# A change to a kernel

A Trainium2 kernel in raw Bass. Each change is traced through the code before it is run; then its result is given, and at the end why.

## The inputs

From the reference program:

~~~python
D_MODEL = 2048
BATCH = 1
SEQ = 256
DEPTH = 2
N_MIXERS = 2
N_LAYERS_A = (DEPTH + 1) // 2
N_LAYERS_B = DEPTH // 2
NORM_EPS = 1e-6
PLE_DIM = 256
D_FF = -(-8 * D_MODEL // (3 * 256)) * 256
LRU_WIDTH = D_MODEL
LRU_HEADS = 8
LRU_BLOCK = LRU_WIDTH // LRU_HEADS
CONV_WIDTH = 4
LRU_C = 8.0
SSD_EXPAND = 2
SSD_INNER = SSD_EXPAND * D_MODEL
SSD_HEAD_DIM = 64
SSD_HEADS = SSD_INNER // SSD_HEAD_DIM
SSD_GROUPS = 8
SSD_HEADS_PER_GROUP = SSD_HEADS // SSD_GROUPS
SSD_STATE = 128
SSD_CHUNK = 128
SSD_CONV_DIM = SSD_INNER + 2 * SSD_GROUPS * SSD_STATE
SSD_IN_DIM = SSD_INNER + SSD_CONV_DIM + SSD_HEADS
SSD_NORM_GROUP = SSD_INNER // SSD_GROUPS
kernel_name = "hybrid_rglru_ssd_swiglu_ple"
~~~

The reference program's inputs, by name, type and shape:

~~~text
x: float32 [1, 256, 2048]
p: float32 [2, 1, 256, 256]
norm_mix_g: float32 [2, 2048]
norm_ffn_g: float32 [2, 2048]
norm_ple_g: float32 [2, 2048]
final_norm_g: float32 [2048]
a_w_in: float32 [1, 2048, 4096]
a_conv_w: float32 [1, 4, 2048]
a_conv_b: float32 [1, 2048]
a_w_gate_r: float32 [1, 8, 256, 256]
a_b_gate_r: float32 [1, 8, 256]
a_w_gate_i: float32 [1, 8, 256, 256]
a_b_gate_i: float32 [1, 8, 256]
a_lambda: float32 [1, 2048]
a_w_out: float32 [1, 2048, 2048]
b_w_in: float32 [1, 2048, 10304]
b_conv_w: float32 [1, 4, 6144]
b_conv_b: float32 [1, 6144]
b_dt_bias: float32 [1, 64]
b_a_log: float32 [1, 64]
b_d_skip: float32 [1, 64]
b_norm_g: float32 [1, 4096]
b_w_out: float32 [1, 4096, 2048]
ffn_w_gate: float32 [2, 2048, 5632]
ffn_w_up: float32 [2, 2048, 5632]
ffn_w_down: float32 [2, 5632, 2048]
ple_w_proj: float32 [2, 256, 2048]
ple_w_gate: float32 [2, 2048, 2048]
~~~

## The kernel

This version passes the check below. Parts that the changes do not touch are left out, as marked.

~~~python
from contextlib import ExitStack
import concourse.bass as bass
from concourse import mybir
F32 = mybir.dt.float32
F32R = mybir.dt.float32r
ALU = mybir.AluOpType
ACT = mybir.ActivationFunctionType
P = 128
SEQ = 256
D = 2048
KT = D // P
EPS = 1e-6
ARENA = 11464
FF_TILES = 44
HALF = FF_TILES // 2
LRU_HEADS = 8
GROUPS = 8
HEADS = 64
GROUP_HEADS = HEADS // GROUPS
CHUNK = 128
RING = 4
LEAD = 3
BLOCK = P
PIECE = 8
HEAD_ORDER = (0, 2, 4, 1, 3, 6, 5, 7)
HEAD_DONE = (4, 5, 7, 8)
WARM = 12
LAST_HEAD = {0: (0, 1), 1: (2, 3), 2: (4,), 3: (5,), 4: (6,), 5: (7,)}
WIDE = ("A2", "F1", "F2", "B2")
LAST = ((0, 4), (4, 4), (8, 4), (12, 2), (14, 2))
# ... lines 31 to 38 stand in the diff
def phase_table():
    t = [("A1", 0, 0, 4, [8] * 16, 8), ("A2", 0, 0, 4, [8] * 8, 4)]
    for layer in range(2):
        if layer == 1:
            for half in range(2):
                t.append(("B1", 1, half, 4, [8] * 20, 10))
                t.append(("B2", 1, half, 4, [8] * 8, 4))
        for half in range(2):
            t.append(("F1", layer, half, HALF // 2, [8] * 8, 4))
            t.append(("F2", layer, half, 4, [6, 5, 6, 5] * 4, 4))
        t.append(("PL", layer, 0, 8, [8, 8, 8, 8, 4], 4))
    out, piece, group = [], 0, 0
    for name, layer, half, iters, widths, groups in t:
        out.append(dict(name=name, layer=layer, half=half, iters=iters, widths=widths, groups=groups,
                        piece0=piece, group0=group))
        piece += iters * len(widths)
        group += iters * groups
    return out
class Chain:
    def __init__(self, engine, semaphore):
        self.engine, self.semaphore, self.total = engine, semaphore, 0
        self.begin(0, 0)
    def begin(self, it, per_iteration):
        self.it, self.per, self.n = it, per_iteration, 0
    def mark(self, instruction):
        instruction.then_inc(self.semaphore, 1)
        self.n += 1
        return self.total + self.it * self.per + self.n
    def need(self, value):
        self.engine.wait_ge(self.semaphore, value)
    def link(self, instruction):
        self.need(self.mark(instruction))
    def latest(self):
        return self.total + self.it * self.per + self.n
    def close(self, iterations=1):
        assert self.per in (0, self.n), (self.per, self.n)
        self.total += iterations * self.n
        self.begin(0, 0)
def trunk(nc, t, out):
    with ExitStack() as ctx:
        def sb(name, shape, dt=F32):
            return ctx.enter_context(nc.sbuf_tensor(name, shape, dt))
        def sem(name):
            return ctx.enter_context(nc.semaphore(name))
        h = sb("h", [P, KT, SEQ])
        R = [sb(f"R{i}", [P, 2, HALF, SEQ], F32R) for i in range(2)]
        wraw = sb("wraw", [P, RING, PIECE * BLOCK])
        whi = sb("whi", [P, RING, PIECE * BLOCK], F32R)
        wlo = sb("wlo", [P, RING, PIECE * BLOCK], F32R)
        rinv = sb("rinv", [P, SEQ])
        rinvh = sb("rinvh", [P, SEQ])
        sumsq = sb("sumsq", [P, SEQ])
        square = sb("square", [P, SEQ])
        grms = sb("grms", [P, SEQ])
        ident = sb("ident", [P, P])
        ones = sb("ones", [P, P])
        causal = sb("causal", [P, CHUNK])
        gains = sb("gains", [P, GAINS])
        apar = sb("apar", [P, KT, A_PAR])
        bpar = sb("bpar", [P, GROUPS, B_PAR])
        hpar = sb("hpar", [HEADS, 2])
        spare = sb("spare", [P, 1])
        arena = sb("arena", [P, ARENA])
        used = [0]
        def scratch(n):
# ... lines 104 to 137 left out
        zt = scratch(4 * SEQ).rearrange("p (n t) -> p n t", n=4)
# ... lines 139 to 145 left out
        dt_r, dt_v, dt_cs, dt_one = [zt[0:HEADS, n, :] for n in range(4)]
        dt_dec = xdec[0:HEADS, 0:CHUNK]
        bank = [ctx.enter_context(nc.psum_tensor(f"bank{i}", [P, 512], F32)) for i in range(8)]
# ... lines 149 to 156 left out
        w_hi, w_lo, w_used, bank_free = sem("w_hi"), sem("w_lo"), sem("w_used"), sem("bank_free")
        g_hi, g_lo, g_used = sem("g_hi"), sem("g_lo"), sem("g_used")
        const_done = sem("const_done")
        dve_own, act_own, pool_own = sem("dve_own"), sem("act_own"), sem("pool_own")
# ... lines 161 to 189 left out
        for ph in phases:
            if ph["name"] == "PL":
                ph.update(iters=1, widths=ph["widths"] * 8, groups=ph["groups"] * 8)
            if ph["name"] in PAIRED:
# ... lines 194 to 196 left out
        def steps(engine, ph, body, chain, per):
            chain.close()
            body(0, True)
            chain.close()
            if ph["iters"] > 2:
                with engine.Fori(1, ph["iters"] - 1) as it:
                    chain.begin(it - 1, per)
                    body(it, False)
            if ph["iters"] > 1:
                chain.begin(ph["iters"] - 2, per)
                body(ph["iters"] - 1, False)
                chain.close(ph["iters"] - 1)
# ... lines 209 to 215 left out
        def norm_of(ph):
            return {("A1", 0): 0, ("F1", 0): 1, ("PL", 0): 2, ("B1", 1): 3, ("F1", 1): 4, ("PL", 1): 5}[
                (ph["name"], ph["layer"])] if ph["name"] in ("A1", "F1", "PL", "B1") and ph["half"] == 0 else None
        def next_norm(ph):
            return {("A2", 0, 0): 1, ("F2", 0, 1): 2, ("PL", 0, 0): 3, ("B2", 1, 1): 4, ("F2", 1, 1): 5,
                    ("PL", 1, 0): 6}.get((ph["name"], ph["layer"], ph["half"]))
        u_buf = {("A1", 0): 0, ("F1", 0): 0, ("PL", 0): 0, ("B1", 1): 1, ("F1", 1): 1, ("PL", 1): 1}
        def source(ph):
            name, layer = ph["name"], ph["layer"]
            if name == "A2":
                return 1
            if name == "B2":
                return 0
            if name == "F2":
                return 1 - u_buf[("F1", layer)]
# ... lines 231 to 238 left out
        def _(sp):
# ... lines 240 to 243 left out
            for index, ph in enumerate(phases):
                src, widths, n = t[ph["name"] + str(ph["layer"])], ph["widths"], len(ph["widths"])
                src0 = ph["half"] * (4 if ph["name"] in PAIRED else ph["iters"])
                def body(it, first, ph=ph, src=src, widths=widths, n=n, src0=src0, index=index):
                    at0 = 0
                    for q, w in enumerate(widths):
# ... lines 250 to 257 left out
                        if ph["name"] == "PL":
                            row, at0 = q // 5, P * PIECE * BLOCK * (q % 5)
                        if ph["name"] in PAIRED:
                            row = it * 2 + q // 4 % 2 + src0
                            at0 = P * w * BLOCK * (q // 8 * 4 + q % 4)
                        sp.dma_start(wraw[:, q % RING, 0:w * BLOCK],
                                     src[at(row), at0:at0 + P * w * BLOCK].rearrange("o (p c) -> (o p) c", p=P)
                                     ).then_inc(w_landed[q % RING], 16)
                        at0 += P * w * BLOCK
                        if index == 0 and first and q == 0:
                            load_x(0, 1)
                        if index == 0 and first and q == 0:
                            sp.dma_start(apar[:], t["apar"]).then_inc(apar_in, 16)
                        if index == 0 and first and q == 2:
                            load_x(2, 3)
                        if index == 0 and first and q == 3:
                            for dst, part in ((bpar, "bpar"), (hpar, "hpar")):
                                sp.dma_start(dst[:], t[part]).then_inc(params_in, 16)
                        if ph["name"] == "A1" and q % 8 == 2:
                            head = it * 2 + q // 8
                            if not (first and q == 2):
                                sp.wait_ge(g_lo, head)
                            sp.dma_start(graw[:, 0:1024], t["gates"][at(head)].rearrange("o p c -> (o p) c")
                                         ).then_inc(g_landed, 16)
                        if ph["name"] == "B1" and q == (13 if first and ph["half"] == 0 else 10):
                            group = it + ph["half"] * 4
                            if first and ph["half"] == 0:
                                sp.wait_ge(cs_out, 16)
                            else:
                                sp.wait_ge(y_mm, group * 2)
                            sp.dma_start(csb, cs_dram[at(group * GROUP_HEADS, GROUP_HEADS), :]
                                         .rearrange("e t -> (e t)").rearrange("(o n) -> o n", o=1)
                                         .broadcast_to([P, GROUP_HEADS * SEQ]).rearrange("p (e t) -> p e t", e=GROUP_HEADS)
                                         ).then_inc(cs_in, 16)
                            if not (first and ph["half"] == 0):
                                sp.wait_ge(y_done_state, group)
                            for e in range(2):
                                sp.dma_start(ebc[64 * e:64 * e + 64],
                                             cs_dram[at(group * GROUP_HEADS, GROUP_HEADS), CHUNK:SEQ]
                                             .rearrange("(j e) t -> e j t", e=2)[e:e + 1].broadcast_to([64, 4, CHUNK])
                                             ).then_inc(eb_in, 16)
                if ph["name"] == "F2" and ph["half"] == 1:
                    if ph["layer"] == 1:
                        sp.wait_ge(p_lo, 1)
                    sp.dma_start(praw, t["pT"][ph["layer"]]).then_inc(p_in, 16)
                if ph["name"] == "F2" and ph["half"] == 1 and ph["layer"] == 0:
                    sp.wait_ge(g_lo, LRU_HEADS)
                    sp.dma_start(graw, t["dtw"]).then_inc(g_landed, 16)
                body(0, True)
                if ph["iters"] > 1:
                    with sp.Fori(1, ph["iters"]) as it:
                        body(it, False)
            for c, (m, n) in enumerate(LAST):
                sp.wait_ge(out_ready, c + 1)
                sp.dma_start(out[:, m:m + n, :], h[:, m:m + n, :]).then_inc(out_done, 16)
            sp.wait_ge(out_done, 16 * len(LAST))
        @block.tensor
        def _(pe):
            def three(dst, hi_w, lo_w, hi_x, lo_x, first, last):
                nc.tensor.matmul(dst, hi_w, hi_x, start=first, stop=False)
                nc.tensor.matmul(dst, hi_w, lo_x, start=False, stop=False)
                return nc.tensor.matmul(dst, lo_w, hi_x, start=False, stop=last)
            def piece(ph, it, q, blocks):
                p = it * len(ph["widths"]) + ph["piece0"] + q
                pe.wait_ge(w_lo, p + 1)
                for b, (before, dst, src, k, first, last) in enumerate(blocks):
# ... lines 324 to 330 stand in the diff
                    nc.tensor.matmul(dst.rearrange("p (s t) -> p s t", s=2), whi[:, q % RING, cols], src[:, :, k, :],
                                     start=first, stop=False)
                    mm = nc.tensor.matmul(dst[:, 0:SEQ], wlo[:, q % RING, cols], src[:, 0, k, :], start=False, stop=last)
                mm.then_inc(w_used, 1)
            def free(ph, it, j):
# ... lines 336 to 342 stand in the diff
                if ph["name"] == "A2":
                    return [(gate_t, LRU_HEADS * 4)]
                last = ph["half"] * 4 + 3
                return [(y_read, last * 4 + 4)] + ([(gvar_done, last + 1)] if PAIRED["B2"][j] == 7 else [])
# ... lines 347 to 353 stand in the diff
                        for j in range(ph["groups"]):
                            for k in range(k0, k0 + KT // 2):
                                before = [free(ph, it, j)] + others_read(ph, it, j) if k == 0 else []
                                if j == 0:
                                    before += operand_ready(k)
                                items.append((before, bank[PAIRED[name][j]][:], src, k, k == 0, k == KT - 1))
                    return items
                for j in range(ph["groups"]):
# ... lines 362 to 374 stand in the diff
                nc.tensor.matmul(bank[7][:, 0:P], ones[:], ones[:], start=True, stop=True)
            mids = 0
            for index, ph in enumerate(phases):
                name, norm = ph["name"], norm_of(ph)
                if name in ("A1", "F1", "PL", "B1"):
                    number = {("A1", 0): 0, ("F1", 0): 1, ("PL", 0): 2, ("B1", 1): 3, ("F1", 1): 4, ("PL", 1): 5}[
                        (name, ph["layer"])]
                    base, tiles, ready = 16 * number, KT, u_ready
                elif name == "A2":
                    base, tiles, ready = 0, KT, y_lo
                elif name == "B2":
                    base, tiles, ready = 16 * ph["half"], KT, yn_lo
                else:
                    base, tiles, ready = mids, HALF, mid_ready
                    mids += HALF
                ahead = {"A1": 1, "A2": KT // 2, "B2": KT // 2}.get(name, tiles - 4)
                def operand_ready(k, base=base, ready=ready, ahead=ahead):
                    if k == 0:
                        return [(ready, base + ahead)]
                    return [(ready, base + k + 1)] if k >= ahead else []
                def decay_products(base=base):
                    pe.wait_ge(g_lo, LRU_HEADS + 2)
                    for k in range(KT):
                        wr = R[1] if k < 8 else R[0]
                        c = slice((k % 8) * 128 % 256, (k % 8) * 128 % 256 + 128)
                        tile = 16 + (k % 8) // 2
                        mm = three(bank[7][:, 0:SEQ], wr[:, 0, tile, c], wr[:, 1, tile, c], R[1][:, 0, k, :],
                                   R[1][:, 1, k, :], k == 0, k == KT - 1)
                    mm.then_inc(dt_mm, 1)
                def decay_columns():
                    pe.wait_ge(cs_done, 1)
                    pe.wait_ge(dec_exp, 1)
                    for c in range(2):
                        nc.tensor.transpose(bank[5][:, c * 64:c * 64 + 64], dt_cs[:, c * CHUNK:(c + 1) * CHUNK],
                                            ident[0:HEADS, 0:HEADS])
                        nc.tensor.transpose(bank[5][:, 128 + c * 64:192 + c * 64], dt_v[:, c * CHUNK:(c + 1) * CHUNK],
                                            ident[0:HEADS, 0:HEADS])
                    nc.tensor.transpose(bank[5][:, 256:320], dt_dec, ident[0:HEADS, 0:HEADS]).then_inc(col_t, 1)
                def body(it, first, ph=ph, name=name, norm=norm, operand_ready=operand_ready):
                    items = matmul_groups(ph, it, operand_ready)
                    if norm == 0 and first:
                        pieces = [items[8 * b:8 * b + 8] for b in HEAD_ORDER]
                        items = [x for part in pieces for x in part] + items[64:]
                    done = 0
                    for q, w in enumerate(ph["widths"]):
                        piece(ph, it, q, items[done:done + w])
                        done += w
                        if norm is not None and first and q == (5 if norm == 0 else 0 if name == "PL" else 1):
                            pe.wait_ge(sumsq_done, sumsq_base(norm + 1))
                            if norm == 0:
                                pe.wait_ge(sumsq2_done, 1)
                                nc.tensor.matmul(bank[6][:, 0:SEQ], ones[:], sumsq2, start=True, stop=False)
                            nc.tensor.matmul(bank[6][:, 0:SEQ], ones[:], sumsq[:], start=norm != 0, stop=True
                                             ).then_inc(stats_done, 1)
                        if name == "B2" and first and q == 3:
                            group_stats(ph["half"] * 4 + 3)
                        if name == "B1" and ph["half"] == 0 and first:
                            if q == 1:
                                decay_products()
                            if q == 9:
                                decay_columns()
                        if name == "A1" and q in ((10, 15) if first else (7, 15)):
                            head = it * 2 + q // 15 if first else it * 2 + q // 8
                            pe.wait_ge(g_lo, head + 1)
# ... lines 439 to 451 left out
                        if name == "B1":
# ... lines 453 to 496 left out
                body(0, True)
                if name in PAIRED:
                    body(1, False)
                if name in PAIRED or name == "PL":
                    continue
                with pe.Fori(1, ph["iters"]) as it:
                    body(it, False)
# ... lines 504 to 508 left out
        def _(act):
# ... lines 510 to 518 left out
            def softexp(n, dst, src):
                act.wait_ge(softexp_in, n)
                nc.scalar.activation(dst, src, ACT.Exp).then_inc(softexp_out, 1)
            def norm(k):
                act.wait_ge(var_done, k + 1)
                nc.scalar.activation(rinv[:], rinvh[:], ACT.Sqrt).then_inc(rinv_done, 1)
# ... lines 525 to 539 left out
            for index, ph in enumerate(phases):
                name, n = ph["name"], len(ph["widths"])
                if name == "PL":
                    gate0 = ph["group0"] + 4
                def split_p_high():
                    act.wait_ge(p_in, 16 * (ph["layer"] + 1))
                    nc.scalar.activation(R[u_buf[("PL", ph["layer"])]][:, 0, 20:22, :],
# ... lines 547 to 551 left out
                def gate_tanh(m):
                    act.wait_ge(bank_free, gate0 + 2 * m + 1)
# ... lines 554 to 584 left out
                def gelu_square(head, hh):
                    act.wait_ge(bank_free, head * 4 + 8)
# ... lines 587 to 608 left out
                def body(it, first, ph=ph, name=name, n=n, index=index):
                    last = isinstance(it, int) and it == ph["iters"] - 1
                    for q in range(n):
# ... lines 612 to 619 left out
                        if name == "PL" and ph["layer"] == 0 and q in (8, 13):
                            split_dt_weights(q // 13)
                        if name == "F2" and ph["half"] == 1 and last and q == 1:
                            split_p_high()
                        if name == "A1" and first and q == 10:
                            act.wait_ge(kk_done, 2)
                        if name in PAIRED and next_norm(ph) is not None and q > 8:
                            j = q - 9
                            k, m = next_norm(ph), it * 8 + j
                            act.wait_ge(bank_free, it * 8 + ph["group0"] + 4 + j + 1)
                            nc.scalar.activation(R[next_u(k)][:, 0, m, :], h[:, m, :], ACT.Copy,
                                                 scale=gains[:, k * KT + m:k * KT + m + 1]).then_inc(uh_done, 1)
                        if name == "A2" and first:
                            for s in LAST_HEAD.get(q, ()):
                                chain_step(LRU_HEADS - 1, 1, s)
                        if name == "B2" and first:
# ... lines 636 to 644 left out
                        if name == "A1":
                            head, hh, s = it * 2 + q // 8, q // 8, q % 8
                            taps_at = {5: 0, 6: 1} if first and q < 8 else {2: 0, 4: 1}
                            if s in taps_at:
                                j = taps_at[s]
                                act.wait_ge(bank_free, it * 8 + ph["group0"] + 4 + hh * 4 + j + 1)
# ... lines 651 to 653 left out
                            if not (first and q < 8):
                                chain_step(head - 1, 1 - hh, {0: 8, 1: 8, 2: 0, 3: 1, 4: 3}.get(s, s) if first else s)
# ... lines 656 to 668 left out
                        if name == "F1":
                            f = it * 2 + ph["layer"] * FF_TILES + ph["half"] * HALF
                            g = it * 4 + ph["group0"] + 4
                            if q in (2, 6):
                                j = q // 4
                                act.wait_ge(bank_free, g + 2 * j + 1)
# ... lines 675 to 680 left out
                        if name == "PL":
# ... lines 682 to 689 left out
                        if name == "B1":
# ... lines 691 to 700 left out
                            if q % 2 == 0 and 2 <= q <= 12:
# ... lines 702 to 704 left out
                                act.wait_ge(bank_free, it * ph["groups"] + ph["group0"] + 4 + nt + 1)
# ... lines 706 to 737 left out
                def z_tanh(it, q, group, group0=ph["group0"]):
                    j = q // 2 - 6
                    act.wait_ge(bank_free, (it - (j == 3)) * 10 + group0 + 4 + q // 2 + 1)
                    nc.scalar.activation(cth[:, j % 2, :], zt[:, j, :], ACT.Tanh).then_inc(z_t, 1)
                def y_square(group):
                    act.wait_ge(yz_done, group * 4 + 4)
                    nc.scalar.activation(ysq, zt, ACT.Square).then_inc(ysq_done, 1)
# ... lines 745 to 747 left out
                def group_hi(group, local):
                    local = local * 4
                    for j in range(4):
                        act.wait_ge(yn_done, group * 4 + j + 1)
                        nc.scalar.activation(R[0][:, 0, at(local + j), :].rearrange("p a t -> p (a t)"), zt[:, j, :], ACT.Copy
                                             ).then_inc(yn_hi, 1)
                steps(act, ph, body, own, 4 if name == "B1" else 0)
# ... lines 755 to 757 left out
        def _(dve):
# ... lines 759 to 797 left out
            def norm(k):
                dve.wait_ge(stats_done, k + 1)
                own.link(V.tensor_scalar(rinvh[:], bank[6][:, 0:SEQ], 1.0 / D, EPS, ALU.mult, ALU.add))
                V.reciprocal(rinvh[:], rinvh[:]).then_inc(var_done, 1)
# ... lines 802 to 804 left out
                own.link(V.tensor_scalar(rinvh[:], rinv[:], 0.5, None, ALU.mult))
            for _ in range(4):
                dve.sem_inc(bank_free, 1)
# ... lines 808 to 859 left out
            for index, ph in enumerate(phases):
                name, n = ph["name"], len(ph["widths"])
                def split_p_low():
                    src = R[u_buf[("PL", ph["layer"])]]
                    dve.wait_ge(p_hi, ph["layer"] + 1)
                    V.tensor_tensor(src[:, 1, 20:22, :], praw.rearrange("p (k t) -> p k t", k=2),
                                    src[:, 0, 20:22, :].bitcast(F32), ALU.subtract).then_inc(p_lo, 1)
                def gated_tile(m, p):
# ... lines 868 to 871 left out
                    V.scalar_tensor_tensor(out=swi_g[:, j, :], in0=swi_t[:, j, :], scalar=1.0,
                                           in1=bank[BANKS4[2 * j + 1]][:, 0:SEQ], op0=ALU.add, op1=ALU.mult
                                           ).then_inc(bank_free, 1)
                    dve.wait_ge(bank_free, g0 + 2 * m + 2)
# ... lines 876 to 880 left out
                if name == "B1" and ph["half"] == 0:
# ... lines 882 to 914 left out
                def fold(number, dst):
                    own.link(V.tensor_reduce(dst, bank[number][:].rearrange("p (s t) -> p t s", s=2), mybir.AxisListType.X, ALU.add))
# ... lines 917 to 951 left out
                def body(it, first, ph=ph, name=name, n=n, index=index):
                    last = isinstance(it, int) and it == ph["iters"] - 1
                    for q in range(n):
# ... lines 955 to 961 left out
                        if name == "PL" and ph["layer"] == 0 and q in (9, 14):
                            split_dt_weights(q // 14)
                        if name == "F2" and ph["half"] == 1 and last and q == 1:
                            split_p_low()
                        if name == "A1" and first:
# ... lines 967 to 972 left out
                        if name == "A2" and first:
                            if q in (0, 6):
                                y_low(LRU_HEADS - 2 + q // 6, q // 6)
                            for s in LAST_HEAD.get(q, ()):
                                chain_step(LRU_HEADS - 1, 1, s)
                        if name == "B2" and first:
# ... lines 979 to 985 left out
                        if name == "A1":
# ... lines 987 to 1001 left out
                            group = ({4: 0, 5: 1, 6: 2, 7: 3} if first and q < 8 else {1: 0, 3: 1, 5: 2, 7: 3}).get(s)
                            if group is not None:
                                dve.wait_ge(w_used, HEAD_DONE[group] if first and q < 8 else p - s + 2 * group + 2)
                                src = BANKS4[group]
                            if group in (0, 1):
# ... lines 1007 to 1009 left out
                                V.tensor_tensor(row, bank[src][:, 0:SEQ], rinv[:], ALU.mult).then_inc(bank_free, 1)
# ... lines 1011 to 1017 left out
                            if group in (2, 3):
# ... lines 1019 to 1021 left out
                                V.tensor_tensor(row, bank[src][:, 0:SEQ], rinv[:], ALU.mult).then_inc(bank_free, 1)
                            if first and q == 8:
                                kk_steps(7)
                        if name in ("A2", "F2", "B2"):
                            per = n // 4
                            if q % per == per - 1 if name == "F2" else q >= 8:
                                j = q // per if name == "F2" else q - 8
# ... lines 1029 to 1031 left out
                                src = bank[PAIRED[name][j] if name in PAIRED else BANKS4[j]]
                                own.link(V.tensor_tensor(row, src[:, 0:SEQ], row, ALU.add))
                                V.tensor_tensor(row, src[:, SEQ:2 * SEQ], row, ALU.add).then_inc(bank_free, 1)
                                if next_norm(ph) is not None:
                                    k = next_norm(ph)
                                    if name in PAIRED and j > 0:
                                        u_low(k, m - 1, m + (k - 1) * KT, next_u(k))
                                    if name not in PAIRED or j == 7:
                                        dve.wait_ge(bank_free, g0 + j + 1)
                                        u_split(k, m, m + (k - 1) * KT + 1, next_u(k))
                        if name == "F1":
                            f = it * 2 + ph["layer"] * FF_TILES + ph["half"] * HALF
                            j = q // 4
                            if q in (1, 5):
                                dve.wait_ge(w_used, p + 1)
                                fold(BANKS4[2 * j], swi_g[:, j, :])
                                V.tensor_tensor(swi_g[:, j, :], swi_g[:, j, :], rinvh[:], ALU.mult).then_inc(bank_free, 1)
                            if q in (3, 7):
                                dve.wait_ge(tanh_done, f + j + 1)
                                own.mark(V.scalar_tensor_tensor(out=swi_g[:, j, :], in0=swi_t[:, j, :], scalar=1.0,
                                                                in1=swi_g[:, j, :], op0=ALU.add, op1=ALU.mult))
                            if q in (3, 7):
                                dve.wait_ge(w_used, p + 1)
                                if not (first and ph["layer"] == 0 and ph["half"] == 0):
                                    dve.wait_ge(mid_ready, f + j - 1)
                                fold(BANKS4[2 * j + 1], swi_u[:, j, :])
                                V.tensor_tensor(swi_u[:, j, :], swi_u[:, j, :], rinv[:], ALU.mult).then_inc(bank_free, 1)
                                dve.wait_ge(bank_free, g0 + 2 * j + 2)
                                own.need(own.latest())
                                V.tensor_tensor(swi_u[:, j, :], swi_g[:, j, :], swi_u[:, j, :], ALU.mult
                                                ).then_inc(mid_done, 1)
                        if name == "PL":
                            if q % 5 == 0 and q:
                                gated_tile(q // 5 * 2 - 1, p - 1)
                            if q % 5 in (1, 4):
                                j = q % 5 // 4
                                dve.wait_ge(w_used, p + 1)
                                V.tensor_tensor(swi_g[:, j, :], bank[BANKS4[2 * j]][:, 0:SEQ], rinvh[:], ALU.mult
                                                ).then_inc(bank_free, 1)
                            if q % 5 == 2:
                                gated_tile(q // 5 * 2, p)
                            if q == n - 1:
                                gated_tile(KT - 1, p)
                        if name == "B1":
                            group = it + ph["half"] * 4
                            very_first = first and ph["half"] == 0
                            if very_first:
                                decay_steps(q)
                            if q == 0 and not first:
                                z_silu(group - 1, 3)
                                group_y(group - 1)
                            if q == 5 and not first:
                                group_var(group - 1)
                            if q == 7 and not first:
                                group_norm(group - 1)
                            if q % 2 == 0 and 2 <= q <= 12:
                                nt = q // 2 - 1
                                dve.wait_ge(tap_done, group * 6 + nt + 1)
                                later_taps(cpad[:, nt % 2], ca[:, nt, :],
                                           lambda k, nt=nt, group=group: flat(bpar[:, at(group), nt * 5 + k:nt * 5 + k + 1]),
                                           conv_done)
                            if q % 2 == 0 and 4 <= q <= 12 or q == 13:
                                nt = (q + 1) // 2 - 2
                                dve.wait_ge(conv_t, group * 6 + nt + 1)
                                V.scalar_tensor_tensor(out=ca[:, nt, :], in0=cth[:, nt % 2, :], scalar=1.0,
# ... lines 1097 to 1103 stand in the diff
                            if q % 2 == 1 and q > 12:
# ... lines 1105 to 1111 stand in the diff
                                dve.wait_ge(ebc_done, group + 1)
                                dve.wait_ge(carry_mm, group + 1)
                                own.mark(V.tensor_tensor(ebc.rearrange("p j t -> p (j t)"), bank[5][:],
                                                         ebc.rearrange("p j t -> p (j t)"), ALU.mult))
                            if q == 14:
                                dve.wait_ge(turned, group + 1)
                                own.mark(V.tensor_tensor(cbm, bank[4][:, 0:256].rearrange("p (c l) -> p c l", c=2),
                                                         causal[:].rearrange("p (c l) -> p c l", c=1)
                                                         .broadcast_to([P, 2, CHUNK]), ALU.mult))
                                own.mark(V.tensor_copy(btok, bank[4][:, 256:384]))
                                def by_head(x):
                                    return x.rearrange("p (e c) -> p e c", e=GROUP_HEADS)
                                def per_head(x):
                                    return x.rearrange("p (e c) -> p e c", c=1).broadcast_to([P, GROUP_HEADS, 64])
                                heads = at(group * GROUP_HEADS, GROUP_HEADS)
                                own.link(V.tensor_tensor(by_head(xtok[:, 0, :]), by_head(bank[5][:]), per_head(dtt[:, 0, heads]),
                                                         ALU.mult))
                                V.tensor_tensor(by_head(xdec), by_head(xtok[:, 0, :]), per_head(wdt[:, heads]),
                                                ALU.mult).then_inc(xdec_done, 1)
                                own.mark(V.tensor_tensor(by_head(xtok[:, 1, :]), by_head(bank[6][:]), per_head(dtt[:, 1, heads]),
                                                         ALU.mult))
                            if q in (15, 17):
                                h0 = 0 if q == 15 else 4
                                dve.wait_ge(exp_done, group * 4 + h0 // 2 + 2)
                                if q == 15:
                                    own.need(own.latest())
                                V.tensor_tensor(csb[:, h0:h0 + 4, :], csb[:, h0:h0 + 4, :],
                                                cbm.rearrange("p c l -> p (c l)").rearrange("p (e n) -> p e n", e=1)
                                                .broadcast_to([P, 4, SEQ]), ALU.mult).then_inc(sc_done, 1)
                def z_silu(group, j):
                    dve.wait_ge(z_t, group * 4 + j + 1)
                    own.mark(V.scalar_tensor_tensor(out=zt[:, j, :], in0=cth[:, j % 2, :], scalar=1.0,
                                                    in1=zt[:, j, :], op0=ALU.add, op1=ALU.mult))
                def group_y(group):
                    dsk = lambda j: flat(bpar[:, at(group), 30 + j:31 + j])
                    dve.wait_ge(y_mm, group * 2 + 2)
                    own.need(own.latest())
                    for j in range(4):
                        src = bank[6 if j < 2 else 4][:, (j % 2) * SEQ:(j % 2 + 1) * SEQ]
                        V.scalar_tensor_tensor(out=ca[:, 2 + j, :], in0=ca[:, 2 + j, :], scalar=dsk(j), in1=src,
                                               op0=ALU.mult, op1=ALU.add).then_inc(y_read, 1)
                    dve.wait_ge(y_read, group * 4 + 4)
                    V.tensor_tensor(ca[:, 2:6, CHUNK:SEQ], ca[:, 2:6, CHUNK:SEQ], ebc, ALU.add).then_inc(y_done_state, 1)
                    dve.wait_ge(y_done_state, group + 1)
                    for j in range(4):
                        V.tensor_tensor(zt[:, j, :], ca[:, 2 + j, :], zt[:, j, :], ALU.mult).then_inc(yz_done, 1)
                def group_var(group):
                    dve.wait_ge(gstat_mm, group + 1)
                    own.link(V.tensor_scalar(grms[:], bank[7][:, 0:SEQ], 1.0 / 512, EPS, ALU.mult, ALU.add))
                    V.reciprocal(grms[:], grms[:]).then_inc(gvar_done, 1)
                def group_norm(group):
                    dve.wait_ge(grinv_done, group + 1)
# ... lines 1164 to 1170 stand in the diff
            norm(6)
            dve.wait_ge(gained, KT)
            for m, n in LAST:
                V.tensor_tensor(h[:, m:m + n, :], gained_h[:, m:m + n, :],
                                rinv[:].rearrange("p (a t) -> p a t", a=1).broadcast_to([P, n, SEQ]), ALU.mult
                                ).then_inc(out_ready, 1)
        @block.gpsimd
        def _(pool):
            G = nc.gpsimd
            own = Chain(pool, pool_own)
            G.memset(ones[:], 1.0).then_inc(const_done, 1)
            own.link(G.memset(ident[:], 0.0))
            own.link(G.memset(causal[:], 1.0))
            G.affine_select(out=ident[:], in_=ident[:], compare_op=ALU.not_equal, fill=1.0, base=0,
                            pattern=[[-1, P]], channel_multiplier=1).then_inc(const_done, 1)
            G.affine_select(out=causal[:], in_=causal[:], compare_op=ALU.is_ge, fill=0.0, base=0,
                            pattern=[[1, CHUNK]], channel_multiplier=-1).then_inc(const_done, 1)
            own.close(1)
            def flat(x):
                return x.rearrange("p a t -> p (a t)")
            def clear(norm):
                if norm:
                    pool.wait_ge(stats_done, norm)
                G.memset(sumsq[:], 0.0).then_inc(sumsq_done, 1)
            def add_square(norm, m):
                pool.wait_ge(sumsq_done, m + sumsq_base(norm) + 1)
                own.link(G.tensor_tensor(square[:], flat(h[:, at(m), :]), flat(h[:, at(m), :]), ALU.mult))
                G.tensor_tensor(sumsq[:], sumsq[:], square[:], ALU.add).then_inc(sumsq_done, 1)
            pool.wait_ge(square8_done[0], 1)
            own.link(G.tensor_tensor(flat_a[:, 0:1024], flat_a[:, 0:1024], flat_a[:, 1024:2048], ALU.add))
            own.link(G.tensor_tensor(flat_a[:, 0:512], flat_a[:, 0:512], flat_a[:, 512:1024], ALU.add))
            G.tensor_tensor(sumsq[:], flat_a[:, 0:256], flat_a[:, 256:512], ALU.add).then_inc(sumsq_done, 1)
            own.close(1)
            for index, ph in enumerate(phases):
                name = ph["name"]
                norm = next_norm(ph)
                if norm is not None:
                    clear(norm)
                if name == "F1":
                    f0 = ph["layer"] * FF_TILES + ph["half"] * HALF
                    dst = R[1 - source(ph)]
                    with pool.Fori(0, ph["iters"]) as it:
                        for j in range(2):
                            pool.wait_ge(mid_hi, it * 2 + f0 + j + 1)
                            G.tensor_tensor(flat(dst[:, 1, at(it * 2 + j), :]), swi_u[:, j, :],
                                            flat(dst[:, 0, at(it * 2 + j), :]).bitcast(F32), ALU.subtract
                                            ).then_inc(mid_ready, 1)
                elif name == "B1":
                    g0 = ph["half"] * 4
                    def y_square(group):
                        pool.wait_ge(ysq_done, group + 1)
                        own.link(G.tensor_tensor(ysq[:, 0:2, :], ysq[:, 0:2, :], ysq[:, 2:4, :], ALU.add))
                        G.tensor_tensor(ysq[:, 0, :], ysq[:, 0, :], ysq[:, 1, :], ALU.add).then_inc(ysum_done, 1)
                    def y_split(group, local):
                        for j in range(4):
                            pool.wait_ge(yn_hi, group * 4 + j + 1)
                            G.tensor_tensor(flat(R[0][:, 1, at(local * 4 + j), :]), zt[:, j, :],
                                            flat(R[0][:, 0, at(local * 4 + j), :]).bitcast(F32), ALU.subtract
                                            ).then_inc(yn_lo, 1)
                    own.close()
                    with pool.Fori(1, 4) as it:
                        own.begin(it - 1, 1)
                        y_square(it + (g0 - 1))
                        y_split(it + (g0 - 1), it - 1)
                    own.close(3)
# ... lines 1236 to 1238 left out
                if norm is not None:
                    if name == "PL":
                        base = ph["layer"] * KT
                        done = h_done
                    else:
                        base, done = ph["group0"] + 4, bank_free
# ... lines 1245 to 1253 left out
def pieces_of(blocks, widths):
    import numpy as np
    out, b = [], 0
    for w in widths:
        out.append(blocks[:, b:b + w].transpose(0, 2, 1, 3).reshape(blocks.shape[0], -1))
        b += w
    assert b == blocks.shape[1]
    return np.concatenate(out, axis=1)
def halves_first(b):
    it, groups, k = b.shape[:3]
# ... lines 1264 to 1266 left out
def lay_out(a):
# ... lines 1268 to 1284 left out
    t["A10"] = pieces_of(np.stack([win[[4 * i, 4 * i + 1, 16 + 4 * i, 17 + 4 * i, 4 * i + 2, 4 * i + 3, 18 + 4 * i,
                                        19 + 4 * i]].reshape(-1, P, P) for i in range(4)]), w["A1"])
    gates = []
    for head in range(LRU_HEADS):
        bs = [blocks_of(a[n][0, head])[m, k] for n in ("a_w_gate_r", "a_w_gate_i") for m in range(2) for k in range(2)]
        gates.append(np.stack(bs, axis=1).reshape(P, 1024))
    t["gates"] = np.stack(gates)
    t["A20"] = pieces_of(halves_first(blocks_of(a["a_w_out"][0]).reshape(4, 4, KT, P, P)), w["A2"])
    bw = a["b_w_in"][0]
    zt, xt = blocks_of(bw[:, :4096]), blocks_of(bw[:, 4096:10240])
    t["B11"] = pieces_of(np.stack([np.concatenate([xt[order[g]], zt[4 * g:4 * g + 4]]).reshape(-1, P, P)
                                   for g in range(GROUPS)]), w["B1"])
# ... lines 1297 to 1299 left out
    t["B21"] = pieces_of(halves_first(bo.reshape(4, 4, 2, 16, P, P).transpose(2, 0, 1, 3, 4, 5).reshape(8, 4, KT, P, P)), w["B2"])
    for l in range(2):
        g, u = blocks_of(a["ffn_w_gate"][l]), blocks_of(a["ffn_w_up"][l])
        t[f"F1{l}"] = pieces_of(np.stack([g, u], axis=1).reshape(FF_TILES // 2, -1, P, P), w["F1"])
        d = blocks_of(a["ffn_w_down"][l])
        t[f"F2{l}"] = pieces_of(d.reshape(4, 4, 2, HALF, P, P).transpose(2, 0, 1, 3, 4, 5).reshape(8, -1, P, P), w["F2"])
        e = np.concatenate([blocks_of(a["ple_w_gate"][l]), blocks_of(a["ple_w_proj"][l])], axis=1)
        t[f"PL{l}"] = pieces_of(e.reshape(8, -1, P, P), w["PL"])
    return {k: np.ascontiguousarray(v) for k, v in t.items()}
def kernel(**inputs):
# ... lines 1310 to 1312 left out
    laid = lay_out({k: _np.asarray(v) for k, v in inputs.items()})
    nc = _bacc.Bacc("TRN2", target_bir_lowering=False, num_devices=1)
    arrays = {f"in_{k}": v for k, v in laid.items()}
    t = {k: nc.dram_tensor(f"in_{k}", v.shape, F32, kind="ExternalInput").ap() for k, v in laid.items()}
# ... lines 1317 to 1320 left out
~~~

## The check

Each version is built for the chip and then run in the instruction-level simulator with its race detector on. The run must end, and the outputs must be finite and agree with the reference within bounds. A version can fail by a data race, a semaphore race, a deadlock, NaN or inf, wrong values, a read of memory that it has not written, or a refusal by the build. The simulator fills memory that was never written with NaN and refuses most reads of bytes that still belong to an earlier tile.

## Change 1, to the kernel above

~~~diff
--- before.py
+++ after.py
@@ -31,8 +31,7 @@
 GELU_C = 0.7978845608028654
 GELU_S = 0.044715 ** 0.5
 BANKS4 = [2, 3, 0, 1]
-BANKS2 = [0, 1]
-PAIRED = {"A2": BANKS4 + [6, 7, 4, 5], "B2": BANKS4 + [5, 6, 4, 7]}
+PAIRED = {"A2": BANKS4 + [6, 7, 4, 5], "B2": [0, 1, 2, 3, 5, 6, 4, 7]}
 GAINS = 7 * KT
 A_PAR = 8
 B_PAR = 38
@@ -324,7 +323,7 @@
                     for s, v in before:
                         pe.wait_ge(s, v)
                     cols = slice(b * BLOCK, (b + 1) * BLOCK)
-                    if ph["name"] not in WIDE:
+                    if ph["name"] not in WIDE and not (ph["name"] == "B1" and q >= 12):
                         mm = three(dst[:, 0:SEQ], whi[:, q % RING, cols], wlo[:, q % RING, cols], src[:, 0, k, :],
                                    src[:, 1, k, :], first, last)
                         continue
@@ -336,7 +335,8 @@
                 n = it * ph["groups"] + ph["group0"] + j
                 if ph["name"] in PAIRED:
                     return (bank_free, n - 3 if it else ph["group0"] + min(j, 3) + 1)
-                return (bank_free, n + (1 if ph["name"] != "B1" else 3))
+                near = j < 2 and (ph["name"] == "B1" and not isinstance(it, int) or ph["name"] == "B2" and isinstance(it, int))
+                return (bank_free, n + (3 if near else 1))
             def others_read(ph, it, j):
                 if it or j < 4:
                     return []
@@ -347,7 +347,6 @@
             def matmul_groups(ph, it, operand_ready):
                 src, name = R[source(ph)], ph["name"]
                 kts = {"F2": HALF}.get(name, KT)
-                banks = BANKS2 if name == "B1" else BANKS4
                 items = []
                 if name in ("A2", "B2"):
                     for k0 in (0, KT // 2):
@@ -362,13 +361,13 @@
                     if name == "PL" and j % 2:
                         for k in range(2):
                             items.append(([free(ph, it, j)] + [(p_lo, ph["layer"] + 1)] if k == 0 else [],
-                                          bank[banks[j % 4]][:], src, 20 + k, k == 0, k == 1))
+                                          bank[BANKS4[j % 4]][:], src, 20 + k, k == 0, k == 1))
                         continue
                     for k in range(kts):
                         before = [free(ph, it, j)] if k == 0 else []
                         if j == 0:
                             before += operand_ready(k)
-                        items.append((before, bank[banks[j % len(banks)]][:], src, k, k == 0, k == kts - 1))
+                        items.append((before, bank[BANKS4[j % 4]][:], src, k, k == 0, k == kts - 1))
                 return items
             pe.wait_ge(const_done, 3)
             for _ in range(WARM):
@@ -1097,7 +1096,7 @@
                                                        in1=ca[:, nt, :], op0=ALU.add, op1=ALU.mult).then_inc(silu_done, 1)
                             if q % 2 == 1:
                                 dve.wait_ge(w_used, p + 1)
-                                src = bank[BANKS2[q // 2 % 2]][:, 0:SEQ]
+                                src = bank[BANKS4[q // 2 % 4]][:, 0:SEQ]
                             if q % 2 == 1 and q < 12:
                                 nt = q // 2
                                 V.tensor_tensor(cpad[:, nt % 2, 3:3 + SEQ], src, rinv[:], ALU.mult).then_inc(bank_free, 1)
@@ -1105,7 +1104,8 @@
                                 j = q // 2 - 6
                                 if j == 0 and not very_first:
                                     dve.wait_ge(yn_lo, group * 4)
-                                V.tensor_tensor(zt[:, j, :], src, rinvh[:], ALU.mult).then_inc(bank_free, 1)
+                                fold(BANKS4[q // 2 % 4], zt[:, j, :])
+                                V.tensor_tensor(zt[:, j, :], zt[:, j, :], rinvh[:], ALU.mult).then_inc(bank_free, 1)
                             if q in (14, 16, 18):
                                 z_silu(group, q // 2 - 7)
                             if q == 18:
@@ -1164,7 +1164,7 @@
                     for j in range(4):
                         V.scalar_tensor_tensor(out=zt[:, j, :], in0=zt[:, j, :], scalar=flat(bpar[:, at(group), 34 + j:35 + j]),
                                                in1=grms[:], op0=ALU.mult, op1=ALU.mult).then_inc(yn_done, 1)
-                steps(dve, ph, body, own, {"A1": 14, "B1": 22, "F1": 6, "PL": 0, "F2": 4}.get(name, 8))
+                steps(dve, ph, body, own, {"A1": 14, "B1": 26, "F1": 6, "PL": 0, "F2": 4}.get(name, 8))
                 own.close()
             dve.wait_ge(h_done, 2 * KT)
             V.tensor_tensor(swi_u[:, 0, :], h[:, KT - 1, :], h[:, KT - 1, :], ALU.mult).then_inc(last_square, 1)
~~~

### Trace

1. The diff, hunk by hunk.
- Constants: `BANKS2` goes. `PAIRED["B2"]` goes from 2,3,0,1,5,6,4,7 to 0,1,2,3,5,6,4,7.
- `piece`: B1 pieces q >= 12 use the wide form, 512 columns plus a correction in 0:256.
- `free`: B1 waits n+3 only for j < 2 in loop trips, otherwise n+1. A B2 term is added to `near`.
- `matmul_groups`: B1 banks go from 0,1 to `BANKS4[j % 4]` = 2,3,0,1. F1, F2 and PL keep `BANKS4`.
- DVE B1: `src` follows `BANKS4[q // 2 % 4]`. The z tiles get a `fold` into `zt[:, j, :]`, then an in-place multiply.
- DVE `steps`: the B1 count goes from 22 to 26.

2. Leftover names: are there other uses of `BANKS2` or the local `banks`? The diff replaces the use in DVE B1 and both uses in `matmul_groups`. No other printed line has either name.

3. Piece and group map. B1 has 20 pieces of 8 blocks and 10 groups of 16 blocks, so group j is pieces 2j and 2j+1. Pieces 12..19 are exactly groups 6..9, and no group mixes forms. On DVE, q=1,3,..,19 gives `q // 2` = 0..9, so bank `BANKS4[j % 4]`: 2,3,0,1,2,3,0,1,2,3. The tensor engine uses the same list. Groups 0..5 read `[:, 0:SEQ]` of three-product results, and groups 6..9 fold 512 columns.

4. Arithmetic of the wide form. The first matmul writes hi·hi to columns 0:256 and hi·lo to 256:512, and its 512 columns fill one bank. The second adds lo·hi to 0:256. The start flag is only on k=0 of the first matmul. By the Trainium skill's account of PSUM accumulation, that clears the bank's bits and the following writes accumulate. The sum over s gives the same three products. Source `R[1][:, :, k, :]` holds hi and lo, both already read by the old form.

5. Reuse of banks inside B1. `bank_free` starts at 4 and gains one per freed group, so waiting for n+1 means groups through n-4 are freed, and n+3 means through n-2.
- Trip 0 of half 0: PL has 32 groups, the last four on 2,3,0,1. B1 j=0 on bank 2 follows PL 28, distance 4. j=1,2,3 are also at distance 4. n+1 suffices.
- Inside a trip, j=4 follows j=0, and so on to j=9 after j=5, distance 4.
- Loop trips 1..3: j=0 on bank 2 follows j=8, distance 2. j=1 on bank 3 follows j=9, distance 2. `not isinstance(it, int)` is true in `pe.Fori`, so both get n+3. j=2 on bank 0 follows j=6, distance 6, and j=3 follows j=7, distance 6. All are covered.

6. Entry to B2. `free` returns from the `PAIRED` branch before `near`, so the B2 term never acts. Is that a hole? At it=0 the threshold is `group0 + min(j, 3) + 1`. j=0 on bank 0 gets B1 groups through group0-4, which is B1 j=6, on bank 0. j=1 gets j=7, bank 1. j=2 gets j=8, bank 2. j=3 gets j=9, bank 3. The reordered list matches this. With the old order, B2 j=0 on bank 2 would have needed j=8; the new order removes that need.

7. B2 second trip: n-3 with n = group0+8+j means B2 group j of trip 0 is freed, which held the same bank. DVE reads `bank[PAIRED[name][j]]`, so it follows the new order. Banks 5,6,4,7 keep their positions, so the `y_read` and `gvar_done` waits still attach to j >= 4 and to j=7.

8. Leaving B2. B1 half 1, trip 0: j=0 on bank 2 follows B2 trip 1 j=2, distance 6; j=1 on bank 3 follows j=3, also 6; j=2 on bank 0 follows j=0, distance 10; j=3 on bank 1 also 10. F1 of layer 1 starts on bank 2, again distance 6. n+1 covers each.

9. The new reduction. `fold` reads PSUM on VectorE and writes fp32 SBUF, the form F1 already uses on `swi_g`. It is one PSUM input, and both calls sit behind `dve.wait_ge(w_used, p + 1)` after the group's last piece. The count is attached to the last matmul, and matmuls complete in order. The multiply reads `zt` right after, and `own.link` waits for the reduction's completion. That closes the same-engine read-after-write which the Trainium skill says the drain alone does not make safe. `bank_free` rises on the multiply, after the fold has finished reading.

10. Who else holds `zt[:, j, :]`? The first write, j=0, waits `yn_lo >= group*4`, so the split of the former group is done; j=1..3 come later on the same queue. `z_tanh` waits for `bank_free` of group 6+j, incremented after the final value, so it never sees the folded intermediate. In the very first trip `dt_r`, `dt_v`, `dt_cs` alias `zt`. The transposes of `dt_cs` and `dt_v` are issued at tensor q=9, before piece 13's matmuls. The new first write sits where the old one did.

11. Chain count. The fold runs at q=13, 15, 17 and 19, one mark each, so 22+4 = 26. Trip 0 runs with per=0 and may differ, as `decay_steps` does. `chain.close` asserts n equals per, which holds.

12. Deadlock: j=0 of a loop trip waits for the former j=8, freed on DVE at q=17, and j=1 for j=9, at q=19. The old n+3 asked for the same. Every other B1 wait is weaker or equal, so no cycle is added.

13. Looser waits let the tensor engine run two groups further ahead. Do banks 4..7 depend on the old distance? Xtok transposes into bank 5 need `ca` of the current group, while `ebc` reads bank 5 late in the preceding trip. For j=6 the tensor engine still needs j=2 of the current trip freed, which is DVE q=5, later than that read. Y reads of banks 6 and 4 are at DVE q=0, earlier still. The guards of those writes are in lines left out (453-496), as is the very first trip's read of bank 5 after `decay_columns`.

14. Do the left-out B1 lines use bank 2 or 3? Printed B1 work outside the projection names only banks 4, 5, 6 and 7. B2 j=0..3 has no `others_read` wait, which fits banks 0..3 having no other user. The state product's bank is not printed, so no fault can be rested on it.

15. Weighing. The riskiest new access is the write to bank 2 by B1 j=0 in a loop trip, only two groups after j=8; `near` giving n+3 closes it. At B2's start the reordered list closes the rest. The remaining risk lies in unprinted bank use and guards. The forecast is a pass.

Verdict before the run: it passes the check (chance of passing: 82 in 100).

### Result

The version passed the check. It also gave the right result on a Trainium2 chip.

## Why change 1 passed

A near version failed with a data race:

~~~text
PsumBankConflict: PSUM bank conflict (core 0): PE WRITE(bank3) and the earlier DVE READ(bank3) both use PSUM bank 3, partitions 0-31, and nothing orders them: the earlier instruction is DVE instruction #1523 and engine PE is only synchronized with DVE instructions through #1519.
Prior Instruction I-19389 : DVE TensorReduce wait:S[w_used]>=520 out=[dt.float32@arena_set+9480:[[11464, 128], [1, 256]]] in=[dt.float32@bank3_set:[[512, 128], [1, 256], [256, 2]]] op=AluOpType.add axis=AxisListType.X  update:S[dve_own]++1
[cut]
~~~

From that version to this one:

~~~diff
--- before.py
+++ after.py
@@ -32,5 +32,5 @@
 GELU_S = 0.044715 ** 0.5
 BANKS4 = [2, 3, 0, 1]
-PAIRED = {"A2": BANKS4 + [6, 7, 4, 5], "B2": BANKS4 + [5, 6, 4, 7]}
+PAIRED = {"A2": BANKS4 + [6, 7, 4, 5], "B2": [0, 1, 2, 3, 5, 6, 4, 7]}
 GAINS = 7 * KT
 A_PAR = 8
~~~

The easiest place to break was the entry to B2, where the tensor engine takes over the banks of B1's last four groups, j=6..9, on `BANKS4[j % 4]` = 0, 1, 2, 3. The first-trip wait is `ph["group0"] + min(j, 3) + 1`. With four initial increments it guarantees only B1 groups through j=6, 7, 8, 9 for B2 j=0, 1, 2, 3. `"B2": [0, 1, 2, 3, 5, 6, 4, 7]` gives each of these B2 groups the bank just guaranteed.

The near version had `BANKS4 + [5, 6, 4, 7]`, so B2 j=1 wrote bank 3 after waiting only through B1 j=7, while bank 3 belonged to j=9. The message fits: a `TensorReduce` on bank 3 waiting for `w_used>=520`. The pieces add up as 64+32+304+40+80 = 520, the last piece of B1's first half, so the read is `fold` of j=9. The PE instruction is not printed; it is likely B2 j=1's first matmul.

The rule comes from the code's waits and the message. The Trainium skill adds that two engines in one bank and quadrant at the same time collide on the chip.

Inside B1's loop trips, `near` gives n+3 for j < 2, covering the two-group distance on banks 2 and 3.

The trace in hindsight. The forecast was right. Step 6 decided it: it counted B1 groups through j=6, 7, 8, 9 against banks 0, 1, 2, 3 and said the old order would have needed more; its example was bank 2, while the run reported bank 3. Step 15 ranked B1's loop entry first and B2's entry second, and the near run failed with exactly the second line missing. Step 11 took the base of 22 from the passing code; printed marks give 14 with the folds, the rest is in left-out lines. Steps 13 and 14 stayed open on left-out guards and banks; the pass settles them for the checker, and the chip gave the right result.

To carry over. When a phase changes its PSUM bank rotation, recount the first groups of the next phase: for each, the last reader of its bank must lie within the group count its wait guarantees or be covered by another wait, as `y_read` and `gvar_done` do for j >= 4 here, or the wait or the bank order must change with it.
